# Transformer trunk with gated delta layer, two feed-forward blocks and sigmoid attention

A Trainium2 kernel in raw Bass, and a series of changes to it. Each change is traced through the code, then its result is given.

The kernel runs a gated delta layer, a feed-forward block, K/V and Q projections, sigmoid attention over eight head pairs, an output projection, a second feed-forward block and a final norm. Operands are split into a high and a low float32r part, so that several matmuls give near-fp32 products in PSUM. In the attention part the tensor engine forms scores and transposes weights, the scalar engine takes sigmoids and copies, the vector engine scans, multiplies and copies, and Pool subtracts to get low parts and writes the results to `XH` and `XL`. Each engine has its own instruction stream, and semaphores order the hand-overs, in the attention part mostly with counts computed from the pair `j` and stage `u`. Double buffers such as `kp`, `sg`, `Pr`, `wt` and `wT` alternate by `u % 2`.

## The inputs

The reference program's inputs, by name, type and shape:

~~~text
x: float32 [1, 1024, 1024]
meta_tokens: float32 [16, 1024]
gdn_norm_g: float32 [1, 1024]
gdn_w_in: float32 [1, 1024, 4112]
gdn_conv_w: float32 [1, 4, 3072]
gdn_a_log: float32 [1, 8]
gdn_dt_bias: float32 [1, 8]
gdn_onorm_g: float32 [1, 128]
gdn_w_out: float32 [1, 1024, 1024]
kv_norm_g: float32 [1024]
w_kv: float32 [1024, 2048]
sb_norm_g: float32 [1, 1024]
sb_w_q: float32 [1, 1024, 1024]
sb_w_o: float32 [1, 1024, 1024]
ffn_norm_g: float32 [2, 1024]
ffn_w_gate_up: float32 [2, 1024, 5632]
ffn_w_down: float32 [2, 2816, 1024]
final_norm_g: float32 [1024]
~~~

## The kernel

This version passes the check below. Parts that the changes do not touch are left out, as marked.

~~~python
import concourse.bass as bass
from concourse import mybir
from contextlib import ExitStack
F32 = mybir.dt.float32
F32R = mybir.dt.float32r
BF16 = mybir.dt.bfloat16
ALU = mybir.AluOpType
ACT = mybir.ActivationFunctionType
D = 1024
KT = D // 128
SEQ = 1024
META = 16
L = SEQ + META
GH, GD = 8, 128
FF = 2816
EPS = 1e-6
C = 104
NC = L // C
HG = 4
GW = HG * C
LEVELS = 7
LTB = 3
NEG = -1e30
QB = SEQ // 128
PAIRS = 8
ALL_CH = [(0, 348), (348, 346), (694, 346)]
SEQ_CH = [(META, 512), (META + 512, 512)]
SEQ_NCH = [(META + 256 * i, 256) for i in range(4)]
FG = FF // 256
class Phase:
    def __init__(self, jobs, ring, chunks, prev, mm_jobs=None):
        self.jobs, self.ring, self.chunks, self.nch = jobs, ring, chunks, len(chunks)
        self.job0 = prev.job0 + prev.jobs if prev else 0
        self.mm0 = prev.mm0 + prev.mm if prev else 0
        self.mm = (jobs if mm_jobs is None else mm_jobs) * self.nch
        self.slot0 = [prev.slot0[s] + prev.used(s) for s in range(6)] if prev else [0] * 6
    def used(self, s):
        return len(range(s, self.jobs, self.ring)) if s < self.ring else 0
P_IN = Phase(32, 4, ALL_CH, None)
P_GO = Phase(8, 4, ALL_CH, P_IN)
P_F0 = Phase(6 * FG, 6, ALL_CH, P_GO, 4 * FG)
P_KV = Phase(16, 4, ALL_CH, P_F0)
P_Q = Phase(8, 4, SEQ_CH, P_KV)
P_O = Phase(8, 4, SEQ_CH, P_Q)
P_F1 = Phase(6 * FG, 6, SEQ_CH, P_O, 4 * FG)
TAKEN0 = {P_IN: 0, P_GO: 96, P_KV: 120, P_Q: 168, P_O: 184}
SMALL = 16
def level_blocks(b):
    full = C // (2 * b)
    rest = C - full * 2 * b
    return ([(0, full, 2 * b)] if full else []) + ([(full * 2 * b, 1, rest)] if rest else [])
CONSTS = 5 + sum(3 if w > 1 << v else 1 for v in range(LEVELS) for _, _, w in level_blocks(1 << v))
# ... lines 53 to 61 left out
GROUPS = pair_groups()
NGR = len(GROUPS)
assert NGR % 2 == 0
def copied(n, engine):
    return sum(g[4] == engine for g in GROUPS[:n])
Z0 = (3 * 512, 0)
def group_numbers(kind, u=0):
    return [n for n, g in enumerate(GROUPS) if g[0] == kind and g[1] == u]
def down_banks(nch):
    return list(range(2 * nch, 8)) + list(range(nch, 2 * nch))
def trunk(nc, x, meta_tokens, gdn_norm_g, gdn_w_in, gdn_conv_w, gdn_a_log, gdn_dt_bias, gdn_onorm_g,
# ... lines 73 to 75 left out
    s_in = nc.dram_tensor("s_in", (NC, 128, 32 * C), F32).ap()
    s_kv = nc.dram_tensor("s_kv", (16, 128, L), F32).ap()
    s_q = nc.dram_tensor("s_q", (8, 128, SEQ), F32).ap()
# ... lines 79 to 87 left out
    with ctx:
        def sem(name):
            return ctx.enter_context(nc.semaphore(name))
        def keep(name, shape, dt=F32):
            return ctx.enter_context(nc.sbuf_tensor(name, shape, dt))
        hT = keep("hT", [128, KT, L])
        XH = keep("XH", [128, KT, L], F32R)
        XL = keep("XL", [128, KT, L], F32R)
# ... lines 96 to 109 left out
        CONV, GN, ON, KVN, SBN, FN, FIN = 0, 96, 104, 105, 113, 121, 137
        with ExitStack() as a:
            def dense(name, shape, dt=F32):
                return a.enter_context(nc.sbuf_tensor(name, shape, dt))
            raw = [dense(f"raw{s}", [128, D]) for s in range(6)]
            WH = [dense(f"WH{s}", [128, D], F32R) for s in range(6)]
            WL = [dense(f"WL{s}", [128, D], F32R) for s in range(6)]
            rs = dense("rs", [128, 2, 348])
            with ExitStack() as b:
                sqb = b.enter_context(nc.sbuf_tensor("sqb", [128, KT, 348], F32))
                xnb = b.enter_context(nc.sbuf_tensor("xnb", [128, KT, 348], F32))
            with ExitStack() as b:
                cin = b.enter_context(nc.sbuf_tensor("cin", [128, L + 3], F32))
                cac = b.enter_context(nc.sbuf_tensor("cac", [128, L], F32))
                obuf = b.enter_context(nc.sbuf_tensor("obuf", [128, 2, L], F32))
            with ExitStack() as b:
                gact = b.enter_context(nc.sbuf_tensor("gact", [128, L], F32))
                aact = b.enter_context(nc.sbuf_tensor("aact", [128, L], F32))
                AH = b.enter_context(nc.sbuf_tensor("AH", [128, 2, L], F32R))
                AL = b.enter_context(nc.sbuf_tensor("AL", [128, 2, L], F32R))
        with ExitStack() as a:
            prow = a.enter_context(nc.sbuf_tensor("prow", [128, 128], F32))
            prow2 = a.enter_context(nc.sbuf_tensor("prow2", [24, 128], F32))
            xin = a.enter_context(nc.sbuf_tensor("xin", [128, 9, D], F32))
        with ExitStack() as a:
            def core(name, shape, dt=F32):
                return a.enter_context(nc.sbuf_tensor(name, shape, dt))
# ... lines 137 to 142 left out
            B = [{n: core(f"{n}{g}", s) for n, s in [
# ... lines 144 to 151 left out
        with ExitStack() as a:
            def att(name, shape, dt=F32):
                return a.enter_context(nc.sbuf_tensor(name, shape, dt))
            kraw = [att(f"kraw{i}", [128, L]) for i in range(2)]
            qraw = [att(f"qraw{i}", [128, SEQ]) for i in range(2)]
            KH = [att(f"KH{i}", [128, L], F32R) for i in range(2)]
            KL = [att(f"KL{i}", [128, L], F32R) for i in range(2)]
            QS = [att(f"QS{i}", [128, SEQ], F32R) for i in range(2)]
# ... lines 160 to 165 left out
            wT = [att(f"wT{i}", [128, 9, 128]) for i in range(2)]
            ot = att("ot", [128, QB, 128])
            oT = att("oT", [128, SEQ])
        with ExitStack() as a:
            fo = a.enter_context(nc.sbuf_tensor("fo", [128, 2, D], F32))
        PS = ctx.enter_context(nc.psum_tensor("PS", [128, 8, 512], F32))
# ... lines 172 to 197 left out
        def xn_needed(norm, ph, ch):
            return XL0[norm] + (ch + 1) * (len(NORMS[norm][0]) // ph.nch)
# ... lines 200 to 203 left out
        c_load, c_gate, c_cur, c_s0 = sem("c_load"), sem("c_gate"), sem("c_cur"), sem("c_s0")
        t_load = [sem("t_load0"), sem("t_load1")]
        (t_vload, t_hi, t_lo, t_z, t_kp, t_sg, t_p, t_w, t_tr, t_ca, t_cd, t_pv, t_o, t_oh, t_ol, t_one) = (
            sem(f"t_{n}") for n in "vload hi lo z kp sg p w tr ca cd pv o oh ol one".split())
        def free(eng, s, n):
            eng.wait_ge(s, n + 1)
        def weights_of(ph, j, layer=0):
            w = {P_GO: w_go, P_KV: w_kvv, P_Q: w_q, P_O: w_o}[ph]
            return w[:, :, ds(j * 128, 128)]
        def slot3(t):
            return t[:, :].rearrange("p (k n) -> p k n", k=KT)
        def ffn_jobs(layer, g, last=False):
            gu, dn = w_gu[layer], w_dn[layer]
            col = g * 256
            return [gu[:, :, ds(FF + col, 128)], gu[:, :, ds(col + 128, 128)],
                    gu[:, :, ds(FF + col + 128, 128)],
                    None if last else gu[:, :, ds(col + 256, 128)], (dn, g * 2), (dn, g * 2 + 1)]
        @block.sync
        def _(sp):
# ... lines 223 to 257 left out
            def plain(ph):
                for l in range(ph.jobs):
                    if l < ph.ring:
                        sp.wait_ge(w_lo, ph.job0)
                    else:
                        sp.wait_ge(w_lo, ph.job0 + l - ph.ring + 1)
                    sp.dma_start(slot3(raw[l % 4]), weights_of(ph, l)).then_inc(raw_in[l % 4], 16)
            def ffn(ph, layer):
                sp.wait_ge(w_lo, ph.job0)
                sp.dma_start(slot3(raw[0]), w_gu[layer][:, :, 0:128]).then_inc(raw_in[0], 16)
                def group(g, first, last):
                    for i, src in enumerate(ffn_jobs(layer, g, last)):
                        if src is None:
                            continue
                        s = (1 + i - (last and i > 3)) % 6
                        if not (first and s):
                            sp.wait_ge(w_lo, g * 6 + (ph.job0 + 1 + i - (last and i > 3) - 5))
                        dst = raw[s]
                        if isinstance(src, tuple):
                            sp.dma_start(dst[:, :], src[0][ds(src[1], 1)].rearrange("a p n -> p (a n)")).then_inc(raw_in[s], 16)
                        else:
                            sp.dma_start(slot3(dst), src).then_inc(raw_in[s], 16)
                group(0, True, False)
                with sp.Fori(1, FG - 1) as g:
                    group(g, False, False)
                group(FG - 1, False, True)
# ... lines 284 to 290 left out
            def load_head(j, b):
                for half in range(2):
                    rows = slice(64 * half, 64 * half + 64)
                    sp.dma_start(kraw[b][rows, :], s_kv[ds(j, 1), 64 * b:64 * b + 64].rearrange("a p n -> p (a n)")).then_inc(t_load[b], 16)
                    sp.dma_start(qraw[b][rows, :], s_q[ds(j, 1), 64 * b:64 * b + 64].rearrange("a p n -> p (a n)")).then_inc(t_load[b], 16)
            def load_v(j):
                sp.dma_start(vT[:, :], s_kv[ds(j + 8, 1)].rearrange("a p n -> p (a n)")).then_inc(t_vload, 16)
# ... lines 298 to 300 left out
            with sp.Fori(0, PAIRS - 1) as i:
                sp.wait_ge(t_lo, i * 4 + 2)
                load_head(i + 1, 0)
                sp.wait_ge(t_tr, i * NGR + 3)
                load_v(i + 1)
                sp.wait_ge(t_lo, i * 4 + 4)
                load_head(i + 1, 1)
            free(sp, t_ol, PAIRS)
            plain(P_O)
            ffn(P_F1, 1)
            for t in range(QB):
                sp.wait_ge(o_cpa, t + 1)
                sp.wait_ge(o_cpv, t + 1)
                sp.dma_start(out[0, t * 128:(t + 1) * 128, :], fo[:, t % 2, :]).then_inc(o_out[t % 2], 16)
            for b in range(2):
                sp.wait_ge(o_out[b], 16 * QB // 2)
            for b in range(2):
                sp.wait_ge(stored[b], 16 * 28)
        @block.gpsimd
        def _(pool):
# ... lines 321 to 430 left out
                    b = B[g]
                    pool.wait_ge(cs["op"][g], c + 1)
                    s3 = b["S"][:, :].rearrange("p (h d) -> p h d", h=HG)
                    egl = b["EG"][:, :].rearrange("p (h j) -> p h j", h=HG)[:, :, C - 1:C]
                    pool.tensor_tensor(s3, s3, egl.broadcast_to([128, HG, 128]), ALU.mult).then_inc(cs["sm2"][g], 1)
                for g in range(2):
                    b = B[g]
                    pool.wait_ge(cs["oc"][g], c + 1)
                    pool.tensor_tensor(b["sq"][:, 0, :], b["o"][:, :], b["o"][:, :], ALU.mult).then_inc(cs["osq"][g], 1)
            for g in range(2):
                pool.wait_ge(cs["ol"][g], NC)
            with pool.Fori(0, 4) as i:
                for s in range(4):
                    pool.wait_ge(taken, i * 12 + (TAKEN0[P_KV] + 3 * (s + 1)))
                    pool.dma_start(s_kv[ds(i * 4 + s, 1)].rearrange("a p n -> p (a n)"), obuf[:, s % 2, :]).then_inc(stored[s % 2], 16)
            with pool.Fori(0, 2) as i:
                for s in range(4):
                    pool.wait_ge(taken, i * 8 + (TAKEN0[P_Q] + 2 * (s + 1)))
                    pool.dma_start(s_q[ds(i * 4 + s, 1)].rearrange("a p n -> p (a n)"), obuf[:, s % 2, 0:SEQ]).then_inc(stored[s % 2], 16)
            for b in range(2):
                pool.wait_ge(stored[b], 16 * 28)
            pool.wait_ge(mm_chunk, P_O.mm0)
            for b in range(2):
                pool.memset(Pr[b][:, L:L + 1], 1.0).then_inc(t_one, 1)
            def split_head(j, b):
                pool.wait_ge(t_hi, j * 4 + (2 * b + 2))
                pool.tensor_tensor(KL[b][:, :], kraw[b][:, :], KH[b][:, :].bitcast(F32), ALU.subtract).then_inc(t_lo, 1)
                pool.wait_ge(t_lo, j * 4 + (2 * b + 1))
                pool.tensor_tensor(QS[b][64:128, :], qraw[b][64:128, :], QS[b][64:128, :].bitcast(F32),
                                   ALU.subtract).then_inc(t_lo, 1)
                pool.wait_ge(t_lo, j * 4 + (2 * b + 2))
            def result(j):
                xh, xl = (X[:, ds(j, 1), META:L].rearrange("p a n -> p (a n)") for X in (XH, XL))
                free(pool, t_ca, (j + 1) * copied(NGR, "act"))
                pool.wait_ge(t_one, 2)
                pool.tensor_copy(xh, oT[:, :]).then_inc(t_oh, 1)
                pool.wait_ge(t_oh, j + 1)
                pool.tensor_tensor(xl, oT[:, :], xh.bitcast(F32), ALU.subtract).then_inc(t_ol, 1)
            pool.sem_inc(t_ol, 1)
            split_head(0, 0)
            split_head(0, 1)
            with pool.Fori(0, PAIRS - 1) as i:
                split_head(i + 1, 0)
                split_head(i + 1, 1)
                result(i)
            result(PAIRS - 1)
        @block.scalar
        def _(act):
            def hi(s, count):
                act.wait_ge(raw_in[s], count)
                act.activation(WH[s][:, :], raw[s][:, :], ACT.Copy).then_inc(w_hi, 1)
            def norm(name, h_ready):
                chs, n0, _ = NORMS[name]
                for j, (t0, n) in enumerate(chs):
                    h_ready(act, j)
                    act.wait_ge(ss_r, n0 + j)
                    act.activation(sqb[:, :, 0:n], hT[:, :, t0:t0 + n], ACT.Square).then_inc(sq_r, 1)
                    act.wait_ge(ss_r, n0 + j + 1)
                    if n0 + j >= 2:
                        act.wait_ge(xn_r, n0 + j - 1)
                    r = rs[:, (n0 + j) % 2, 0:n]
                    act.activation(r, PS[:, j, 0:n], ACT.Ln, bias=epsc[:, 0:1], scale=1.0 / D).then_inc(ssln, 1)
                    act.wait_ge(ssln, n0 + j + 1)
                    act.activation(r, r, ACT.Exp, scale=-0.5).then_inc(r_r, 1)
                    act.wait_ge(xn_r, n0 + j + 1)
                    if name != "fin":
                        act.activation(XH[:, :, t0:t0 + n], xnb[:, :, 0:n], ACT.Copy).then_inc(xh_r, 1)
            for t in range(9):
                n = META if t == 8 else 128
                t0 = 0 if t == 8 else META + 128 * t
                act.wait_ge(x_tr, 2 * t + 1)
                act.activation(hT[:, 0:4, t0:t0 + n],
                               PS[:, 2 * (t % 3), :].rearrange("p (k n) -> p k n", k=4)[:, :, 0:n], ACT.Copy).then_inc(x_cpa, 1)
            act.wait_ge(x_cpa, 9)
            norm("gdn", lambda e, j: e.wait_ge(x_cpv, 9))
            act.wait_ge(ab_in, 16)
            act.activation(wabH[:, :, :], wab[:, :, :], ACT.Copy).then_inc(ab_h, 1)
            for s in range(4):
                hi(s, 16)
            act.wait_ge(xl_r, 3)
            def in_job(h, s, last):
                b = s % 2
                for ch, (t0, n) in enumerate(ALL_CH):
                    act.wait_ge(mm_chunk, h * 12 + (3 * s + ch + 1))
                    src = PS[:, 3 * b + ch, 0:n]
                    if s < 3:
                        act.activation(cin[:, 3 + t0:3 + t0 + n], src, ACT.Copy).then_inc(taken, 1)
                    else:
                        if ch == 0:
                            act.wait_ge(stored[1], h * 32 + 16)
                        act.activation(obuf[:, 1, t0:t0 + n], src, ACT.Silu).then_inc(taken, 1)
                if not last:
                    hi(s, h * 16 + 32)
                if s < 3:
# ... lines 525 to 539 left out
            act.wait_ge(sml, 13)
            act.activation(sm[:, :, 0:8], PS[0:C, 7, 0:8 * NC].rearrange("p (c h) -> p c h", h=8), ACT.Copy).then_inc(sml, 1)
            act.wait_ge(sml, 14)
            act.activation(t80[3][:, :, :], sm[:, :, 0:8], ACT.Exp).then_inc(sml, 1)
            with act.Fori(0, NC) as c:
# ... lines 545 to 559 left out
                for g in range(2):
                    b = B[g]
                    act.wait_ge(cs["tr"][g], c + 1)
                    act.activation(b["K"][:, :], PS[0:C, 4 * g + 2, :], ACT.Copy)
                    act.activation(b["V"][:, :], PS[0:C, 4 * g + 3, :], ACT.Copy).then_inc(cs["kt"][g], 1)
                for v in range(LEVELS - 1):
                    for g in range(2):
                        b = B[g]
                        act.wait_ge(cs["x"][g], c * (LEVELS - 1) + v + 1)
                        act.activation(b["X"][:, :], PS[0:C, 4 * g + 1, 0:GW], ACT.Copy).then_inc(cs["xc"][g], 1)
                for g in range(2):
                    b = B[g]
                    act.wait_ge(cs["wt"][g], c + 1)
                    act.activation(b["WT"][:, :], PS[:, 4 * g, 0:GW], ACT.Copy).then_inc(cs["wtc"][g], 1)
                for g in range(2):
                    b = B[g]
                    act.wait_ge(cs["op"][g], c + 1)
                    act.activation(b["o"][:, :], PS[:, 4 * g + 2, 0:GW], ACT.Copy).then_inc(cs["oc"][g], 1)
                for g in range(2):
                    b = B[g]
# ... lines 580 to 583 left out
                for g in range(2):
                    b = B[g]
                    act.wait_ge(cs["on2"][g], c + 1)
                    act.activation(XH[:, HG * g:HG * g + HG, ds(c * C, C)],
                                   b["on"][:, :].rearrange("p (h j) -> p h j", h=HG), ACT.Copy).then_inc(cs["oh"][g], 1)
            for g in range(2):
                act.wait_ge(cs["ol"][g], NC)
            def first_splits(ph):
                act.wait_ge(mm_chunk, ph.mm0)
                for s in range(4):
                    hi(s, 16 * (ph.slot0[s] + 1))
            def next_split(ph, l):
                if l + 4 < ph.jobs:
                    act.wait_ge(mm_chunk, ph.mm0 + ph.nch * (l + 1))
                    hi(l % 4, 16 * (ph.slot0[l % 4] + l // 4 + 2))
            def ffn(ph, layer, name, h_ready):
                nch, chs = ph.nch, ph.chunks
                t00 = chs[0][0]
                W = chs[-1][0] + chs[-1][1] - t00
                DU = 8 * nch
                d0 = 24 * FG * layer
                a0 = 6 * FG * layer
                def activate(g, t):
                    for ch, (t0, n) in enumerate(chs):
                        act.wait_ge(mm_chunk, g * (4 * nch) + (ph.mm0 + 2 * nch * t + ch + 1))
                        if ch == 0:
                            act.wait_ge(act_a, g * (2 * nch) + (a0 + nch * t))
                        act.activation(gact[:, t0 - t00:t0 - t00 + n], PS[:, ch, 0:n], ACT.Silu).then_inc(silu_g, 1)
                    act.wait_ge(act_a, g * (2 * nch) + (a0 + nch * (t + 1)))
                    act.wait_ge(d_mm, g * DU + d0)
                    act.activation(AH[:, t, 0:W], aact[:, 0:W], ACT.Copy).then_inc(act_h, 1)
                def body(g, nxt):
                    activate(g, 0)
                    activate(g, 1)
                    if nxt:
                        for s in (1, 2, 3, 4):
                            act.wait_ge(mm_chunk, g * (4 * nch) + (ph.mm0 + nch * (s + 1)))
                            hi(s, g * 16 + 16 * (ph.slot0[s] + 2))
                        act.wait_ge(d_mm, g * DU + (d0 + DU))
                        hi(5, g * 16 + 16 * (ph.slot0[5] + 2))
                    if nxt == 1:
                        hi(0, g * 16 + 16 * (ph.slot0[0] + 3))
                act.wait_ge(mm_chunk, ph.mm0)
                hi(0, 16 * (ph.slot0[0] + 1))
                norm(name, h_ready)
                for s in range(1, 6):
                    hi(s, 16 * (ph.slot0[s] + 1))
                act.wait_ge(mm_chunk, ph.mm0 + nch)
                hi(0, 16 * (ph.slot0[0] + 2))
                act.wait_ge(xl_r, XL0[name] + len(NORMS[name][0]))
                with act.Fori(0, FG - 2) as g:
                    body(g, 1)
                body(FG - 2, 2)
                body(FG - 1, 0)
# ... lines 638 to 641 left out
            def project(ph, name, tiles0):
                act.wait_ge(xl_r, XL0[name] + len(NORMS[name][0]))
                for l in range(ph.jobs):
                    b = l % 2
                    act.wait_ge(stored[b], 16 * ((tiles0 + l) // 2))
                    for ch, (t0, n) in enumerate(ph.chunks):
                        o0 = t0 - ph.chunks[0][0]
                        act.wait_ge(mm_chunk, ph.mm0 + ph.nch * l + ch + 1)
                        act.activation(obuf[:, b, o0:o0 + n], PS[:, ph.nch * b + ch, 0:n], ACT.Copy).then_inc(taken, 1)
                    next_split(ph, l)
            first_splits(P_KV)
# ... lines 653 to 656 left out
            for b in range(2):
                act.wait_ge(stored[b], 16 * 24)
            norm("sb", lambda e, j: None)
            project(P_Q, "sb", 48)
            PSf = PS[:, :, :].rearrange("p b n -> p (b n)")
            def sigmoids(j, u):
                i, b = u % QB, u % 2
                n = META + 128 * (i + 1)
                z = PSf[:, Z0[b]:Z0[b] + n]
                act.wait_ge(t_z, j * 16 + (u + 1))
                free(act, t_p, j * 16 + max(u - 1, 0))
                act.activation(kp[b][:, 0:n], z, ACT.Sigmoid, scale=-0.125).then_inc(t_kp, 1)
                free(act, t_w, j * 16 + max(u - 1, 0))
                act.activation(sg[b][:, 0:n], z, ACT.Sigmoid, scale=0.125).then_inc(t_sg, 1)
            def copy_group(j, n):
                kind, u, k0, nb, _ = GROUPS[n]
                src = PS[:, 5 + n % 2, 0:128 * nb].rearrange("p (k n) -> p k n", n=128)
                rows = META if k0 == 8 else 128
                act.wait_ge(t_tr, j * NGR + (n + 1))
                if kind == "O":
                    free(act, t_ol, j)
                    act.activation(oT[:, 128 * k0:128 * (k0 + nb)], PS[:, 5 + n % 2, 0:128 * nb], ACT.Copy).then_inc(t_ca, 1)
                    return
                if kind == "W":
                    free(act, t_pv, j * 16 + max(u - 1, 0))
                dst = Vt if kind == "V" else wT[u % 2]
                act.activation(dst[0:rows, k0:k0 + nb, :], src[0:rows], ACT.Copy).then_inc(t_ca, 1)
            def split_head(j, b):
                act.wait_ge(t_load[b], j * 64 + 64)
                act.activation(KH[b][:, :], kraw[b][:, :], ACT.Copy).then_inc(t_hi, 1)
                act.activation(QS[b][:, :], qraw[b][:, :], ACT.Copy).then_inc(t_hi, 1)
            def pair(j, last):
                for n in group_numbers("V"):
                    copy_group(j, n)
                for u in range(2 * QB):
                    if not (last and u == 2 * QB - 1):
                        sigmoids(j, u + 1)
                    for n in group_numbers("W", u):
                        if GROUPS[n][4] == "act":
                            copy_group(j, n)
                    if u == QB:
                        head_out(j, 0)
                    if u == QB + 1 and not last:
                        split_head(j + 1, 0)
                if not last:
                    split_head(j + 1, 1)
                head_out(j, 1)
                for n in group_numbers("O"):
                    copy_group(j, n)
            def head_out(j, b):
                free(act, t_pv, j * 16 + (8 * b + 8))
                act.activation(ot[:, :, 64 * b:64 * b + 64], PS[:, 7, :].rearrange("p (i d) -> p i d", d=64), ACT.Copy).then_inc(t_o, 1)
            act.sem_inc(t_ca, 1)
            split_head(0, 0)
            split_head(0, 1)
            sigmoids(0, 0)
            with act.Fori(0, PAIRS - 1) as j:
                pair(j, False)
            pair(PAIRS - 1, True)
            free(act, t_ol, PAIRS)
            first_splits(P_O)
            for l in range(P_O.jobs):
                next_split(P_O, l)
            ffn(P_F1, 1, "f1", lambda e, j: e.wait_ge(taken, TAKEN0[P_O] + P_O.mm))
            act.wait_ge(d_mm, 24 * FG + 16 * FG)
            norm("fin", lambda e, j: e.wait_ge(d_add, 24 * FG + 16 * (FG - 1) + 8 * (j // 2 + 1)))
            for t in range(QB):
                act.wait_ge(o_tr, 2 * t + 1)
                if t >= 2:
                    act.wait_ge(o_out[t % 2], 16 * (t // 2))
                act.activation(fo[:, t % 2, 0:512], PS[:, 4 + 2 * (t % 2), :], ACT.Copy).then_inc(o_cpa, 1)
        @block.vector
        def _(dve):
            own = {"n": 0}
            def norm(name):
                chs, n0, col = NORMS[name]
                for j, (t0, n) in enumerate(chs):
                    dve.wait_ge(r_r, n0 + j + 1)
                    if name != "fin" and n0 + j:
                        dve.wait_ge(xl_r, n0 + j)
                        dve.wait_ge(xh_r, n0 + j)
# ... lines 738 to 752 left out
            def lo(s, count):
                dve.wait_ge(w_hi, count)
                dve.tensor_tensor(WL[s][:, :], raw[s][:, :], WH[s][:, :].bitcast(F32), ALU.subtract).then_inc(w_lo, 1)
# ... lines 756 to 774 left out
            dve.tensor_copy(ab[:, :, :], PS[0:C, 6, 0:16 * NC].rearrange("p (c n) -> p c n", n=16)).then_inc(ab_cp, 1)
            def in_job(h, s, last):
                if s < 3:
                    dve.wait_ge(taken, h * 12 + (3 * s + 3))
                    dve.wait_ge(ob, h * 3 + s)
                    dve.wait_ge(cin0, 1)
                    for i in range(4):
                        w = pvec[:, ds(h + (CONV + 24 * i + 8 * s), 1)]
                        dve.wait_ge(conv, h * 12 + (4 * s + i))
                        if i == 0:
                            y = dve.tensor_scalar(cac[:, :], cin[:, 0:L], w, None, ALU.mult)
                        else:
                            y = dve.scalar_tensor_tensor(cac[:, :], cin[:, i:i + L], w, cac[:, :], ALU.mult, ALU.add)
                        y.then_inc(conv, 1)
                if not last:
                    lo(s, h * 4 + (s + 5))
            with dve.Fori(0, GH - 1) as h:
# ... lines 792 to 801 left out
            dve.wait_ge(sml, 6)
            dve.tensor_scalar(t80[0][:, :, :], t80[0][:, :, :], 0.0, None, ALU.max).then_inc(sml, 1)
            dve.wait_ge(sml, 7)
            dve.tensor_tensor(t80[0][:, :, :], t80[0][:, :, :], t80[1][:, :, :], ALU.add).then_inc(sml, 1)
            dve.tensor_scalar(t80[2][:, :, :], t80[2][:, :, :], 1.0, None, ALU.add).then_inc(sml, 1)
            dve.wait_ge(sml, 9)
            dve.scalar_tensor_tensor(sm[:, :, 32:40], t80[0][:, :, :], -1.0, alog[:, :].unsqueeze(1).broadcast_to([C, NC, 8]),
                                     ALU.mult, ALU.mult).then_inc(sml, 1)
            dve.reciprocal(sm[:, :, 16:24], t80[2][:, :, :]).then_inc(sml, 1)
            dve.wait_ge(sml, 11)
            dve.tensor_scalar(sm[:, :, 8:16], sm[:, :, 16:24], -1.0, None, ALU.mult).then_inc(sml, 1)
            dve.wait_ge(sml, 15)
            dve.tensor_scalar(sm[:, :, 24:32], t80[3][:, :, :], -1.0, None, ALU.mult).then_inc(sml, 1)
            with dve.Fori(0, NC) as c:
                dve.wait_ge(c_cur, c + 1)
# ... lines 817 to 889 left out
            def add_phase(ph):
                for s in range(4):
                    lo(s, ph.job0 + s + 1)
                for l in range(ph.jobs):
                    for ch, (t0, n) in enumerate(ph.chunks):
                        dve.wait_ge(mm_chunk, ph.mm0 + ph.nch * l + ch + 1)
                        dst = hT[:, l, t0:t0 + n]
                        dve.tensor_tensor(dst, PS[:, ph.nch * (l % 2) + ch, 0:n], dst, ALU.add).then_inc(taken, 1)
                    if l + 4 < ph.jobs:
                        lo(l % 4, ph.job0 + l + 5)
            def ffn(ph, layer):
                nch, chs = ph.nch, ph.chunks
                t00 = chs[0][0]
                W = chs[-1][0] + chs[-1][1] - t00
                DU = 8 * nch
                d0 = 0 if layer == 0 else 24 * FG
                a0 = 0 if layer == 0 else 6 * FG
                banks = down_banks(nch)
                lo(0, ph.job0 + 1)
                norm("f0" if layer == 0 else "f1")
                for s in range(1, 6):
                    lo(s, ph.job0 + s + 1)
                lo(0, ph.job0 + 7)
                def tile(g, t):
                    for ch, (t0, n) in enumerate(chs):
                        dve.wait_ge(silu_g, g * (2 * nch) + (a0 + nch * t + ch + 1))
                        dve.wait_ge(mm_chunk, g * (4 * nch) + (ph.mm0 + nch * (2 * t + 1) + ch + 1))
                        if ch == 0:
                            dve.wait_ge(act_h, g * 2 + (t + 2 * FG * layer))
                            dve.wait_ge(act_l, g * 2 + (t + 2 * FG * layer))
                        o = slice(t0 - t00, t0 - t00 + n)
                        dve.tensor_tensor(aact[:, o], PS[:, nch + ch, 0:n], gact[:, o], ALU.mult).then_inc(act_a, 1)
                    dve.wait_ge(act_h, g * 2 + (t + 1 + 2 * FG * layer))
                    dve.wait_ge(act_a, g * (2 * nch) + (a0 + nch * (t + 1)))
                    dve.tensor_tensor(AL[:, t, 0:W], aact[:, 0:W], AH[:, t, 0:W].bitcast(F32), ALU.subtract).then_inc(act_l, 1)
                def body(g, nxt):
                    j = ph.job0 + 7
                    tile(g, 0)
                    tile(g, 1)
                    if nxt:
                        for k, s in enumerate((1, 2, 3, 4)):
                            lo(s, g * 6 + (j + k + 1))
                    for u in range(DU):
                        ch, m = u // 8, u % 8
                        t0, n = chs[ch]
                        dve.wait_ge(d_mm, g * DU + (d0 + u + 1))
                        if u == 0:
                            dve.wait_ge(d_add, g * DU + d0)
                        dst = hT[:, m, t0:t0 + n]
                        dve.tensor_tensor(dst, PS[:, banks[u % len(banks)], 0:n], dst, ALU.add).then_inc(d_add, 1)
                    if nxt:
                        lo(5, g * 6 + (j + 5))
                    if nxt == 1:
                        lo(0, g * 6 + (j + 6))
                with dve.Fori(0, FG - 2) as g:
                    body(g, 1)
                body(FG - 2, 2)
                body(FG - 1, 0)
# ... lines 948 to 958 left out
            norm("sb")
            for l in range(P_Q.jobs - 4):
                lo(l % 4, P_Q.job0 + l + 5)
            dve.wait_ge(t_one, 2)
            dve.sem_inc(t_p, 1)
            dve.sem_inc(t_w, 1)
            def copy_groups(j, u):
                for n in group_numbers("W", u):
                    _, _, k0, nb, engine = GROUPS[n]
                    if engine != "dve":
                        continue
                    rows = META if k0 == 8 else 128
                    dve.wait_ge(t_tr, j * NGR + (n + 1))
                    free(dve, t_pv, j * 16 + max(u - 1, 0))
                    dve.tensor_copy(wT[u % 2][0:rows, k0:k0 + nb, :],
                                    PS[0:rows, 5 + n % 2, 0:128 * nb].rearrange("p (k n) -> p k n", n=128)).then_inc(t_cd, 1)
            with dve.Fori(0, PAIRS) as j:
                for u in range(2 * QB):
                    i, b = u % QB, u % 2
                    n = META + 128 * (i + 1)
                    dve.wait_ge(t_kp, j * 16 + (u + 1))
                    free(dve, t_w, j * 16 + u)
                    dve.tensor_tensor_scan(Pr[b][:, L - n:L][:, ::-1], kp[b][:, 0:n][:, ::-1], kp[b][:, 0:n][:, ::-1], 1.0,
                                           ALU.mult, ALU.bypass).then_inc(t_p, 1)
                    free(dve, t_p, j * 16 + (u + 1))
                    dve.wait_ge(t_sg, j * 16 + (u + 1))
                    dve.wait_ge(t_tr, j * NGR + (group_numbers("W", u - 2)[-1] + 1 if u >= 2 else 1))
                    dve.tensor_tensor(wt[b][:, 0:n], Pr[b][:, L - n + 1:L + 1], sg[b][:, 0:n], ALU.mult).then_inc(t_w, 1)
                    if u:
                        copy_groups(j, u - 1)
                copy_groups(j, 2 * QB - 1)
            add_phase(P_O)
            ffn(P_F1, 1)
            norm("fin")
            for t in range(QB):
                dve.wait_ge(o_tr, 2 * t + 2)
                if t >= 2:
                    dve.wait_ge(o_out[t % 2], 16 * (t // 2))
                dve.tensor_copy(fo[:, t % 2, 512:1024], PS[:, 5 + 2 * (t % 2), :]).then_inc(o_cpv, 1)
        @block.tensor
        def _(pe):
            def norm(name):
                chs, n0, _ = NORMS[name]
                for j, (t0, n) in enumerate(chs):
                    pe.wait_ge(sq_r, n0 + j + 1)
                    for k in range(KT):
                        m = pe.matmul(PS[:, j, 0:n], ones[:, :], sqb[:, k, 0:n], start=(k == 0), stop=(k == KT - 1))
                    m.then_inc(ss_r, 1)
            def chunk(s, bank, t0, n):
                for k in range(KT):
                    wh, wl = WH[s][:, 128 * k:128 * k + 128], WL[s][:, 128 * k:128 * k + 128]
                    xh, xl = XH[:, k, t0:t0 + n], XL[:, k, t0:t0 + n]
                    pe.matmul(PS[:, bank, 0:n], wl, xh, start=(k == 0), stop=False)
                    pe.matmul(PS[:, bank, 0:n], wh, xl, start=False, stop=False)
                    m = pe.matmul(PS[:, bank, 0:n], wh, xh, start=False, stop=(k == KT - 1))
                m.then_inc(mm_chunk, 1)
# ... lines 1015 to 1057 left out
            def hd(t, h, w=C):
                return t[:, h * w:(h + 1) * w]
# ... lines 1060 to 1151 left out
            def dense(ph, norm_name):
                t_base = TAKEN0[ph]
                for l in range(ph.jobs):
                    s = l % 4
                    pe.wait_ge(w_lo, ph.job0 + l + 1)
                    for ch, (t0, n) in enumerate(ph.chunks):
                        if l == 0 and norm_name:
                            pe.wait_ge(xl_r, xn_needed(norm_name, ph, ch))
                        if l >= 2:
                            pe.wait_ge(taken, t_base + ph.nch * (l - 2) + ch + 1)
                        chunk(s, ph.nch * (l % 2) + ch, t0, n)
            def ffn(ph, layer, name):
                nch, chs = ph.nch, ph.chunks
                DU = 8 * nch
                d0 = 0 if layer == 0 else 24 * FG
                s0 = 0 if layer == 0 else 6 * FG
                banks = down_banks(nch)
                t00 = chs[0][0]
                pe.wait_ge(w_lo, ph.job0 + 1)
                for ch, (t0, n) in enumerate(chs):
                    pe.wait_ge(xl_r, xn_needed(name, ph, ch))
                    chunk(0, ch, t0, n)
                def down(g, sa, sb):
                    pe.wait_ge(act_l, g * 2 + (2 + 2 * FG * layer))
                    for u in range(DU):
                        ch, m = u // 8, u % 8
                        t0, n = chs[ch]
                        bank = PS[:, banks[u % len(banks)], 0:n]
                        if u >= len(banks):
                            pe.wait_ge(d_add, g * DU + (d0 + u - len(banks) + 1))
                        for t, s in ((0, sa), (1, sb)):
                            wh, wl = WH[s][:, 128 * m:128 * m + 128], WL[s][:, 128 * m:128 * m + 128]
                            ah, al = AH[:, t, t0 - t00:t0 - t00 + n], AL[:, t, t0 - t00:t0 - t00 + n]
                            pe.matmul(bank, wl, ah, start=(t == 0), stop=False)
                            pe.matmul(bank, wh, al, start=False, stop=False)
                            y = pe.matmul(bank, wh, ah, start=False, stop=(t == 1))
                        y.then_inc(d_mm, 1)
                def body(g, last):
                    j = ph.job0 + 1
                    for k, (s, bank0) in enumerate(((1, nch), (2, 0), (3, nch), (4, 0))):
                        if k == 3 and last:
                            break
                        pe.wait_ge(w_lo, g * 6 + (j + k + 1))
                        if k == 0:
                            pe.wait_ge(d_add, g * DU + d0)
                        if k == 1:
                            pe.wait_ge(silu_g, g * (2 * nch) + (s0 + nch))
                        if k == 2:
                            pe.wait_ge(act_a, g * (2 * nch) + (s0 + nch))
                        if k == 3:
                            pe.wait_ge(silu_g, g * (2 * nch) + (s0 + 2 * nch))
                        for ch, (t0, n) in enumerate(chs):
                            chunk(s, bank0 + ch, t0, n)
                    if last:
                        pe.wait_ge(w_lo, g * 6 + (j + 5))
                        down(g, 4, 5)
                    else:
                        pe.wait_ge(w_lo, g * 6 + (j + 6))
                        down(g, 5, 0)
                with pe.Fori(0, FG - 1) as g:
                    body(g, False)
                body(FG - 1, True)
            dense(P_GO, None)
            norm("f0")
            ffn(P_F0, 0, "f0")
# ... lines 1217 to 1222 left out
            def scores(j, u):
                h, i, b = u // QB % 2, u % QB, u % 2
                n, q = META + 128 * (i + 1), QS[h][:, 128 * i:128 * i + 128]
                if i == 0:
                    pe.wait_ge(t_lo, j * 4 + (2 * (u // QB) + 2))
                if u >= 2:
                    pe.wait_ge(t_sg, j * 16 + (u - 1))
                for c0 in range(0, n, 512):
# ... lines 1231 to 1233 left out
                    pe.matmul(z, q, KL[h][:, c0:c1], start=True, stop=False)
                    m = pe.matmul(z, q, KH[h][:, c0:c1], start=False, stop=m0 >= c1)
                    if m0 < c1:
                        m = pe.matmul(PSf[:, Z0[b] + m0:Z0[b] + c1], identb[:, :], maskb[:, m0 - n + 128:c1 - n + 128],
                                      start=False, stop=True)
                m.then_inc(t_z, 1)
            def group(j, n):
                kind, u, k0, nb, _ = GROUPS[n]
# ... lines 1242 to 1254 left out
            def weigh(j, u):
                i, h = u % QB, u // QB
                gs = group_numbers("W", u)
                for n in gs:
# ... lines 1259 to 1261 left out
                    else:
                        pe.wait_ge(t_cd, j * copied(NGR, "dve") + copied(n + 1, "dve"))
                    if u == QB and n == gs[0]:
                        pe.wait_ge(t_o, j * 2 + 1)
                    for k in range(k0, k0 + nb):
# ... lines 1267 to 1269 left out
                m.then_inc(t_pv, 1)
            def pair(j, last):
                pe.wait_ge(t_vload, j * 16 + 16)
                for n in group_numbers("V"):
                    group(j, n)
                for u in range(2 * QB):
                    pe.wait_ge(t_w, j * 16 + (u + 2))
                    ns = group_numbers("W", u)
                    group(j, ns[0])
                    if not (last and u + 2 >= 2 * QB):
                        scores(j, u + 2)
                    for n in ns[1:]:
                        group(j, n)
                    if u:
                        weigh(j, u - 1)
                weigh(j, 2 * QB - 1)
                pe.wait_ge(t_o, j * 2 + 2)
                for n in group_numbers("O"):
                    group(j, n)
# ... lines 1289 to 1294 left out
            free(pe, t_ol, PAIRS)
            dense(P_O, None)
            norm("f1")
            ffn(P_F1, 1, "f1")
            norm("fin")
            for t in range(QB):
                if t == 0:
                    pe.wait_ge(d_add, 24 * FG + 16 * FG)
# ... lines 1303 to 1311 left out
_INS = ["x", "meta_tokens", "gdn_norm_g", "gdn_w_in", "gdn_conv_w", "gdn_a_log", "gdn_dt_bias", "gdn_onorm_g",
        "gdn_w_out", "kv_norm_g", "w_kv", "sb_norm_g", "sb_w_q", "sb_w_o", "ffn_norm_g", "ffn_w_gate_up",
        "ffn_w_down", "final_norm_g"]
def kernel(**inputs):
# ... lines 1316 to 1321 left out
    for name in _INS:
        a = _np.ascontiguousarray(inputs[name])
        arrays[f"in_{name}"] = a
        args.append(nc.dram_tensor(f"in_{name}", a.shape, _mybir.dt.from_np(a.dtype), kind="ExternalInput").ap())
    out = nc.dram_tensor("out_0", (1, SEQ, D), _mybir.dt.float32, kind="ExternalOutput").ap()
# ... lines 1327 to 1330 left out
~~~

## The check

Each version is built for the chip and then run in the instruction-level simulator with its race detector on. The run must end, and the outputs must be finite and agree with the reference within bounds. A version can fail by a data race (a PSUM bank conflict among them), a semaphore race, a deadlock, NaN or inf, wrong values, a read of memory that it has not written, or a refusal by the build. The simulator fills memory that was never written with NaN and refuses most reads of bytes that still belong to an earlier tile.

## Change 1, to the kernel above

~~~diff
--- before.py
+++ after.py
@@ -452,26 +452,28 @@
             pool.wait_ge(mm_chunk, P_O.mm0)
             for b in range(2):
                 pool.memset(Pr[b][:, L:L + 1], 1.0).then_inc(t_one, 1)
-            def split_head(j, b):
+            def split_head(j, b, n_z):
+                pool.wait_ge(t_load[b], j * 64 + 64)
+                if n_z is not None:
+                    pool.wait_ge(t_z, n_z)
+                pool.tensor_copy(KH[b][:, :], kraw[b][:, :]).then_inc(t_hi, 1)
+                pool.tensor_copy(QS[b][:, :], qraw[b][:, :]).then_inc(t_hi, 1)
                 pool.wait_ge(t_hi, j * 4 + (2 * b + 2))
                 pool.tensor_tensor(KL[b][:, :], kraw[b][:, :], KH[b][:, :].bitcast(F32), ALU.subtract).then_inc(t_lo, 1)
-                pool.wait_ge(t_lo, j * 4 + (2 * b + 1))
                 pool.tensor_tensor(QS[b][64:128, :], qraw[b][64:128, :], QS[b][64:128, :].bitcast(F32),
                                    ALU.subtract).then_inc(t_lo, 1)
-                pool.wait_ge(t_lo, j * 4 + (2 * b + 2))
             def result(j):
                 xh, xl = (X[:, ds(j, 1), META:L].rearrange("p a n -> p (a n)") for X in (XH, XL))
                 free(pool, t_ca, (j + 1) * copied(NGR, "act"))
-                pool.wait_ge(t_one, 2)
                 pool.tensor_copy(xh, oT[:, :]).then_inc(t_oh, 1)
                 pool.wait_ge(t_oh, j + 1)
                 pool.tensor_tensor(xl, oT[:, :], xh.bitcast(F32), ALU.subtract).then_inc(t_ol, 1)
             pool.sem_inc(t_ol, 1)
-            split_head(0, 0)
-            split_head(0, 1)
+            split_head(0, 0, None)
+            split_head(0, 1, None)
             with pool.Fori(0, PAIRS - 1) as i:
-                split_head(i + 1, 0)
-                split_head(i + 1, 1)
+                split_head(i + 1, 0, i * 16 + 8)
+                split_head(i + 1, 1, i * 16 + 16)
                 result(i)
             result(PAIRS - 1)
         @block.scalar
@@ -696,10 +698,6 @@
                             copy_group(j, n)
                     if u == QB:
                         head_out(j, 0)
-                    if u == QB + 1 and not last:
-                        split_head(j + 1, 0)
-                if not last:
-                    split_head(j + 1, 1)
                 head_out(j, 1)
                 for n in group_numbers("O"):
                     copy_group(j, n)
@@ -980,6 +978,8 @@
                     free(dve, t_w, j * 16 + u)
                     dve.tensor_tensor_scan(Pr[b][:, L - n:L][:, ::-1], kp[b][:, 0:n][:, ::-1], kp[b][:, 0:n][:, ::-1], 1.0,
                                            ALU.mult, ALU.bypass).then_inc(t_p, 1)
+                    if u:
+                        copy_groups(j, u - 1)
                     free(dve, t_p, j * 16 + (u + 1))
                     dve.wait_ge(t_sg, j * 16 + (u + 1))
                     dve.wait_ge(t_tr, j * NGR + (group_numbers("W", u - 2)[-1] + 1 if u >= 2 else 1))
~~~

The change gives Pool's `split_head` the `KH` and `QS` copies, removes the scalar engine's in-loop split calls and some Pool waits, and adds an earlier `copy_groups` call. Two things are to be checked: whether `t_hi` rises once per copy that its waits count, with one engine writing `KH` and `QS`, and whether `t_cd` rises once per group that `weigh` counts.

Pool's `split_head` now issues two copies per head, each with `.then_inc(t_hi, 1)`, so four per pair. On the scalar engine the calls inside `pair` are gone, but its own `split_head` and the calls `split_head(0, 0)` and `split_head(0, 1)` after `act.sem_inc(t_ca, 1)` still stand. For pair 0 `t_hi` rises by eight where the waits count four, so the waits of pair 1, at 6 and 8, can pass before its copies.

In pair 0 both engines copy `kraw[0]` into `KH[0]` behind `t_load[0]` at 64. Pool's `n_z` is `None`, and neither engine waits for the other before its copy. Two engines write `KH[0]` unordered, a data race. A late scalar copy into `QS[0]` could also undo Pool's subtraction on rows 64 to 127.

For `t_cd`, the added call leaves the later one standing: stages 0 to 14 are copied twice, with two counts per group and two unordered writes to `wT`. Pool's `t_lo` waits are missing as well. Both faults come later, because the `KH[0]` copy is the first that Pool's `split_head` issues, and the vector loop needs scores that wait for `t_lo`.

Verdict: it fails with a data race.

Result: the version failed with a data race.

~~~text
RaceCondition: Single-core race (core 0)
WRITE(KH0) without proper synchronization with prior op WRITE(KH0) which is Activation instruction #831, but this WRITE is only synchronized with Activation instructions through #830.
Prior Instruction I-1689 : ACT Activation wait:S[t_load0]>=64 out=[dt.float32r@KH0_set:[[1040, 128], [1, 1040]]] in=[dt.float32@kraw0_set:[[1040, 128], [1, 1040]], 0, 1, 0] func=ActivationFunctionType.Copy  update:S[t_hi]++1
Current Instruction I-820 :  PL TensorCopy wait:S[t_load0]>=64 out=[dt.float32r@KH0_set:[[1040, 128], [1, 1040]]] in=[dt.float32@kraw0_set:[[1040, 128], [1, 1040]]]  update:S[t_hi]++1
~~~

## Change 2, to the kernel above

~~~diff
--- before.py
+++ after.py
@@ -462,7 +462,6 @@
             def result(j):
                 xh, xl = (X[:, ds(j, 1), META:L].rearrange("p a n -> p (a n)") for X in (XH, XL))
                 free(pool, t_ca, (j + 1) * copied(NGR, "act"))
-                pool.wait_ge(t_one, 2)
                 pool.tensor_copy(xh, oT[:, :]).then_inc(t_oh, 1)
                 pool.wait_ge(t_oh, j + 1)
                 pool.tensor_tensor(xl, oT[:, :], xh.bitcast(F32), ALU.subtract).then_inc(t_ol, 1)
~~~

The change removes Pool's wait on `t_one` before the copy of `oT` into `xh` in `result`. Two things are to be checked: whether every reader of the column of `Pr` set by the memsets is still ordered behind them by another `t_one` wait, and whether the `t_ca` wait alone orders the `xh` copy after all it depends on.

The memsets write column `L` of `Pr[0]` and `Pr[1]` and raise `t_one` to 2. Its reader is the vector multiply, through `Pr[b][:, L - n + 1:L + 1]`; the scan writes only `L - n:L`. The vector engine executes `dve.wait_ge(t_one, 2)` before its attention loop, so each multiply stands behind both memsets. No printed Pool line reads `Pr`, so the first place holds.

The `xh` copy reads `oT` and writes `XH`. `free(pool, t_ca, (j + 1) * copied(NGR, "act"))` asks for one seed, from `act.sem_inc(t_ca, 1)`, plus the scalar copies of pairs 0 to j, among them those into `oT`. That count also lies behind `t_one`: the copied weights were transposed after `t_w`, whose seed and multiplies follow the vector engine's `t_one` wait.

Older matmul reads of `XH` are closed by `pool.wait_ge(mm_chunk, P_O.mm0)`. In the loop the Pool instruction in front, the `QS` subtraction, is closed by the last `t_lo` wait in `split_head`; in front of the last `result` it is the 128-row `xl` subtraction of the pair before, which has the same rows and another slice of `XH` and `XL`. The next scalar write of `oT` waits on `t_ol`. Every dependence of the copy keeps a wait of its own.

Verdict: it passes the check.

Result: the version passed the check.

## Change 3, to the kernel above

~~~diff
--- before.py
+++ after.py
@@ -452,7 +452,13 @@
             pool.wait_ge(mm_chunk, P_O.mm0)
             for b in range(2):
                 pool.memset(Pr[b][:, L:L + 1], 1.0).then_inc(t_one, 1)
-            def split_head(j, b):
+            def split_head(j, b, n_z):
+                pool.wait_ge(t_load[b], j * 64 + 64)
+                if n_z is not None:
+                    pool.wait_ge(t_z, n_z)
+                pool.wait_ge(t_one, 2)
+                pool.tensor_copy(KH[b][:, :], kraw[b][:, :]).then_inc(t_hi, 1)
+                pool.tensor_copy(QS[b][:, :], qraw[b][:, :]).then_inc(t_hi, 1)
                 pool.wait_ge(t_hi, j * 4 + (2 * b + 2))
                 pool.tensor_tensor(KL[b][:, :], kraw[b][:, :], KH[b][:, :].bitcast(F32), ALU.subtract).then_inc(t_lo, 1)
                 pool.wait_ge(t_lo, j * 4 + (2 * b + 1))
@@ -467,11 +473,11 @@
                 pool.wait_ge(t_oh, j + 1)
                 pool.tensor_tensor(xl, oT[:, :], xh.bitcast(F32), ALU.subtract).then_inc(t_ol, 1)
             pool.sem_inc(t_ol, 1)
-            split_head(0, 0)
-            split_head(0, 1)
+            split_head(0, 0, None)
+            split_head(0, 1, None)
             with pool.Fori(0, PAIRS - 1) as i:
-                split_head(i + 1, 0)
-                split_head(i + 1, 1)
+                split_head(i + 1, 0, i * 16 + 8)
+                split_head(i + 1, 1, i * 16 + 16)
                 result(i)
             result(PAIRS - 1)
         @block.scalar
@@ -681,10 +687,6 @@
                     free(act, t_pv, j * 16 + max(u - 1, 0))
                 dst = Vt if kind == "V" else wT[u % 2]
                 act.activation(dst[0:rows, k0:k0 + nb, :], src[0:rows], ACT.Copy).then_inc(t_ca, 1)
-            def split_head(j, b):
-                act.wait_ge(t_load[b], j * 64 + 64)
-                act.activation(KH[b][:, :], kraw[b][:, :], ACT.Copy).then_inc(t_hi, 1)
-                act.activation(QS[b][:, :], qraw[b][:, :], ACT.Copy).then_inc(t_hi, 1)
             def pair(j, last):
                 for n in group_numbers("V"):
                     copy_group(j, n)
@@ -696,10 +698,6 @@
                             copy_group(j, n)
                     if u == QB:
                         head_out(j, 0)
-                    if u == QB + 1 and not last:
-                        split_head(j + 1, 0)
-                if not last:
-                    split_head(j + 1, 1)
                 head_out(j, 1)
                 for n in group_numbers("O"):
                     copy_group(j, n)
@@ -707,8 +705,6 @@
                 free(act, t_pv, j * 16 + (8 * b + 8))
                 act.activation(ot[:, :, 64 * b:64 * b + 64], PS[:, 7, :].rearrange("p (i d) -> p i d", d=64), ACT.Copy).then_inc(t_o, 1)
             act.sem_inc(t_ca, 1)
-            split_head(0, 0)
-            split_head(0, 1)
             sigmoids(0, 0)
             with act.Fori(0, PAIRS - 1) as j:
                 pair(j, False)
@@ -980,6 +976,8 @@
                     free(dve, t_w, j * 16 + u)
                     dve.tensor_tensor_scan(Pr[b][:, L - n:L][:, ::-1], kp[b][:, 0:n][:, ::-1], kp[b][:, 0:n][:, ::-1], 1.0,
                                            ALU.mult, ALU.bypass).then_inc(t_p, 1)
+                    if u:
+                        copy_groups(j, u - 1)
                     free(dve, t_p, j * 16 + (u + 1))
                     dve.wait_ge(t_sg, j * 16 + (u + 1))
                     dve.wait_ge(t_tr, j * NGR + (group_numbers("W", u - 2)[-1] + 1 if u >= 2 else 1))
~~~

The change moves the `KH` and `QS` copies from the scalar engine to Pool's `split_head`, behind `t_load`, `t_z` and `t_one` waits, and adds a `copy_groups` call after the scan. Two things are to be checked: whether `t_z` at `n_z` covers every matmul reading the old `KH`, `KL` and `QS`, and whether `t_cd` rises once per group that `weigh` counts.

`scores(j, u)` reads `QS[h]`, `KL[h]` and `KH[h]` with `h = u // QB % 2` and raises `t_z` once, on its last matmul; `sigmoids` numbers it `j * 16 + (u + 1)`. Head 0 of pair i is `u` 0 to 7, so `i * 16 + 8` covers it; head 1 is `u` 8 to 15, so `i * 16 + 16` covers it. Matmuls complete in program order, so all reads of the old operands are over before Pool overwrites them. Pool is now the only writer of `KH`, and two `t_hi` counts per head match `j * 4 + (2 * b + 2)`.

The vector loop calls `copy_groups(j, u - 1)` after the scan and again after the multiply. For `u` from 1 to 15 each `"dve"` group is copied twice, and `t_cd` rises by two where `weigh` counts one.

Both copies write the same slice of `wT`, for an even stage `wT[0]`. The second one's `t_tr` and `t_pv` counts were already met by the first, and the `t_p` wait between them ends at the scan issued before the first copy. No vector wait covers that copy. The second write races with it at its issue, before its surplus count exists.

Verdict: it fails with a data race.

Result: the version failed with a data race.

~~~text
RaceCondition: Single-core race (core 0)
WRITE(wT0) without proper synchronization with prior op WRITE(wT0) which is DVE instruction #1246, but this WRITE is only synchronized with DVE instructions through #1245.
Prior Instruction I-3465 : DVE TensorCopy wait:S[t_pv]>=R[DVE_tmp_3443] out=[dt.float32@wT0_set+1024:[[1152, 16], [1, 128]]] in=[dt.float32@PS_set+2560:[[4096, 16], [1, 128]]]  update:S[t_cd]++1
Current Instruction I-3474 : DVE TensorCopy wait:S[t_pv]>=R[DVE_tmp_3443] out=[dt.float32@wT0_set+1024:[[1152, 16], [1, 128]]] in=[dt.float32@PS_set+2560:[[4096, 16], [1, 128]]]  update:S[t_cd]++1
  Fi
~~~
